# A change to a kernel

A Trainium2 kernel in Tile for eight cores. Each change is traced through the code before it is run; then its result is given, and at the end why.

## The inputs

From the reference program:

~~~python
D_MODEL = 1024
BATCH = 1
SEQ = 1024
DEPTH = 1
CHUNK = 64
MIX_WIDTH = D_MODEL
CONV_WIDTH = MIX_WIDTH // 2
POOL_WIDTH = MIX_WIDTH - CONV_WIDTH
CONV_HEADS = 8
CONV_K = 3
POOL_WINDOWS = (2, 4, 8, 16)
POOL_GROUPS = len(POOL_WINDOWS)
POOL_GROUP_WIDTH = POOL_WIDTH // POOL_GROUPS
IN_PROJ_WIDTH = 3 * CONV_WIDTH + POOL_WIDTH
D_FF = 4 * D_MODEL
EPS = 1e-6
kernel_name = "hybrid_shortconv_multipool_block"
_drawn_inputs = setup_float32
def setup_float32(seed: int = 0) -> dict:
    key = jax.random.key(0)
    ks = jax.random.split(key, 12)
    f32 = jnp.float32
    x = jax.random.normal(ks[0], (BATCH, SEQ, D_MODEL), f32)
    norm_mix_g = 1.0 + 0.05 * jax.random.normal(ks[1], (DEPTH, D_MODEL), f32)
    w_in = jax.random.normal(ks[2], (DEPTH, D_MODEL, IN_PROJ_WIDTH), f32) * D_MODEL ** -0.5
    conv_w = jax.random.normal(ks[3], (DEPTH, CONV_K, CONV_WIDTH), f32) * CONV_K ** -0.5
    pool_w = jax.random.normal(ks[4], (DEPTH, POOL_GROUPS, POOL_GROUP_WIDTH, POOL_GROUP_WIDTH), f32) * POOL_GROUP_WIDTH ** -0.5
    pool_scale = 1.0 + 0.1 * jax.random.normal(ks[5], (DEPTH, POOL_WIDTH), f32)
    w_out = jax.random.normal(ks[6], (DEPTH, MIX_WIDTH, D_MODEL), f32) * MIX_WIDTH ** -0.5
    norm_mlp_g = 1.0 + 0.05 * jax.random.normal(ks[7], (DEPTH, D_MODEL), f32)
    w_ff1 = jax.random.normal(ks[8], (DEPTH, D_MODEL, D_FF), f32) * D_MODEL ** -0.5
    w_ff2 = jax.random.normal(ks[9], (DEPTH, D_FF, D_MODEL), f32) * D_FF ** -0.5
    norm_final_g = 1.0 + 0.05 * jax.random.normal(ks[10], (D_MODEL,), f32)
    return {"x": x, "norm_mix_g": norm_mix_g, "w_in": w_in, "conv_w": conv_w,
            "pool_w": pool_w, "pool_scale": pool_scale, "w_out": w_out,
            "norm_mlp_g": norm_mlp_g, "w_ff1": w_ff1, "w_ff2": w_ff2,
            "norm_final_g": norm_final_g}
def setup_float32(seed=0):
    import zlib
    import numpy as np
    out = dict(_drawn_inputs(seed))
    spreads = {}
    factors = {}
    for name, (base, spread) in spreads.items():
        noise = np.random.default_rng([zlib.crc32(name.encode()), seed]).standard_normal(out[name].shape)
        drawn = base * np.exp(spread * noise) if base else spread * noise
        out[name] = __import__('jax').numpy.asarray(drawn.astype(out[name].dtype))
    for name, factor in factors.items():
        out[name] = (out[name] * factor).astype(out[name].dtype)
    return out
def setup_inputs():
    return {k: jnp.asarray(v).astype(jnp.bfloat16) for k, v in setup_float32(0).items()}
~~~

## The kernel

This version passes the check below.

~~~python
import numpy as np
import ml_dtypes
from concourse import mybir, bass
from concourse.libnrt import PhysicalAddress, get_dma_mask_from_physical, logical_to_physical_core_id
from concourse.kernels.custom_comms.operand import remote_transfer, DstId
BF = mybir.dt.bfloat16
F32 = mybir.dt.float32
ACT = mybir.ActivationFunctionType
ALU = mybir.AluOpType
ET = mybir.EngineType
WINDOWS = (2, 4, 8, 16)
EPS = 1e-6
D = 1024
def input_shard_spec():
    return {
        "conv_w": (None, None, "hbm"),
        "pool_w": (None, "hbm", None, None),
        "pool_scale": (None, "hbm"),
        "w_ff1": (None, None, "hbm"),
        "w_ff2": (None, "hbm", None),
    }
def _tables():
    main = np.zeros((8, 128, 512), np.float32)
    halo = np.zeros((8, 32, 544), np.float32)
    for core in range(8):
        half = core % 2
        for b, blk in enumerate((core ^ 1, core)):
            for j in range(16):
                halo[core, b * 16 + j, 512 + b * 16 + j] = 0.0 if blk == 0 else 1.0
            for g in range(2):
                w = WINDOWS[2 * half + g]
                col = (b * 2 + g) * 128
                for t in range(128):
                    cnt = min(blk * 128 + t + 1, w)
                    for s in range(t - w + 1, t + 1):
                        if s >= 0:
                            main[core, s, col + t] += 1.0 / cnt
                        elif blk > 0:
                            halo[core, b * 16 + 16 + s, col + t] += 1.0 / cnt
                    main[core, t, col + t] -= 1.0
    to = lambda a: a.reshape(-1, a.shape[-1]).astype(ml_dtypes.bfloat16)
    sel = (np.arange(128)[:, None] % 32 == np.arange(128)[None, :] % 32).astype(np.float32) / D
    return to(main), to(halo), np.eye(128, dtype=np.float32).astype(ml_dtypes.bfloat16), sel
def kernel(tc, ins, outs):
    nc = tc.nc
    x, w_in, w_out = ins["x"][0], ins["w_in"][0], ins["w_out"][0]
    w_ff1, w_ff2 = ins["w_ff1"][0], ins["w_ff2"][0]
    out = outs[0][0]
    main_np, halo_np, id_np, sel_np = _tables()
    main_t = nc.inline_tensor(main_np, name="tblmain")
    halo_t = nc.inline_tensor(halo_np, name="tblhalo")
    id_t = nc.inline_tensor(id_np, name="tblid")
    sel_t = nc.inline_tensor(sel_np, name="tblsel")
    with (
        tc.sbuf_pool(name="wts", bufs=1) as wp,
        tc.sbuf_pool(name="act", bufs=1) as ap,
        tc.sbuf_pool(name="tmp", bufs=3) as tp,
        tc.psum_pool(name="ps", bufs=8) as pp,
        tc.manual_schedule(engines={ET.PE, ET.Activation, ET.DVE, ET.Pool, ET.SP}),
    ):
        def bank(dtype=F32):
            return pp.tile([128, 512 if dtype == F32 else 1024], dtype, name="bank", tag="bank")
        def sb(shape, dtype, name, pool=ap):
            return pool.tile(shape, dtype, name=name)
        xb = [sb([128, D], BF, f"x{i}") for i in range(2)]
        xh = sb([32, D], BF, "xh")
        xt = sb([128, 4, 256], BF, "xt")
        tbl = sb([128, 512], BF, "tbl")
        htbl = sb([32, 544], BF, "htbl")
        ident = sb([128, 128], BF, "ident")
        sel = sb([128, 128], F32, "sel")
        win = sb([128, 4, 8, 256], BF, "win")
        wout = sb([128, 4, D], BF, "wout")
        wf1 = sb([128, 8, 2048], BF, "wf1")
        wf2 = sb([128, 16, D], BF, "wf2")
        poolw = sb([128, 2, 128], BF, "poolw")
        grow = sb([8, 128], BF, "grow")
        vrow = sb([16, 128], BF, "vrow")
        gfin = sb([128, 256], BF, "gfin")
        warm = sb([128, 512], BF, "warm")
        ones = sb([128, 128], F32, "ones")
        epst = sb([128, 1], F32, "epst")
        scr = sb([128, 1], F32, "scr")
        ssq = sb([128, 3], F32, "ssq")
        def behind(later, earlier):
            tc.add_manual_dep(later.ins, earlier.ins.name,
                              mybir.DependencyInfo(mybir.DependencyClass.Sync, mybir.DependencyReason.DATA), reason="pace")
        nc.vector.memset(warm[:], 0.0)
        nc.vector.memset(epst[:], EPS)
        nc.vector.memset(ssq[:], 1.0)
        nc.vector.memset(ones[:], 1.0)
        diag = sb([128, 260], F32, "diag")
        nc.gpsimd.memset(diag[:], 0.0)
        nc.scalar.dma_start(out=ident[:], in_=id_t[:, :])
        nc.gpsimd.dma_start(out=grow[:], in_=ins["norm_mix_g"][0].rearrange("(k p) -> k p", p=128))
        w1r = w_ff1.rearrange("(k p) f -> p k f", p=128)
        w2r = w_ff2.rearrange("(k p) c -> p k c", p=128)
        def load1(i):
            ks, fs = slice(4 * (i % 2), 4 * (i % 2) + 4), slice(256 * (i // 2), 256 * (i // 2) + 256)
            return nc.sync.dma_start(out=wf1[:, ks, fs], in_=w1r[:, ks, fs])
        w_in_r = w_in.rearrange("(k p) c -> p k c", p=128)
        for arm in tc.SwitchCoreId([ET.SP, ET.Activation, ET.Pool]):
            own = arm.logical % 8
            peer = own ^ 1
            half = own % 2
            def in_cols(seg):
                return w_in_r[:, :, half * 256 + seg * 512:half * 256 + seg * 512 + 256]
            for c, eng in ((0, nc.sync), (512, nc.scalar)):
                eng.dma_start(out=xb[0][:, c:c + 512], in_=x[peer * 128:peer * 128 + 128, c:c + 512])
            nc.scalar.dma_start(out=xb[1][:], in_=x[own * 128:own * 128 + 128, :])
            for b, blk in enumerate((peer, own)):
                h0 = (blk * 128 + 1008) % 1024
                nc.gpsimd.dma_start(out=xh[b * 16:b * 16 + 16, :], in_=x[h0:h0 + 16, :])
            nc.gpsimd.dma_start(out=htbl[:], in_=halo_t[own * 32:own * 32 + 32, :])
            for k in (0, 4):
                nc.sync.dma_start(out=win[:, 3, k:k + 4], in_=in_cols(3)[:, k:k + 4])
            nc.sync.dma_start(out=win[:, 0], in_=in_cols(0))
            nc.sync.dma_start(out=win[:, 2], in_=in_cols(2))
            nc.sync.dma_start(out=tbl[:], in_=main_t[own * 128:own * 128 + 128, :])
            nc.sync.dma_start(out=win[:, 1], in_=in_cols(1))
            for i in range(2):
                nc.sync.dma_start(out=wout[:, 2 * i:2 * i + 2, :],
                                  in_=w_out[half * 256 + i * 512:half * 256 + i * 512 + 256, :].rearrange("(e p) c -> p e c", p=128))
            load1(0)
            for q in range(4):
                nc.sync.dma_start(out=xt[32 * q:32 * q + 32],
                                  in_=x[own * 128:own * 128 + 128, 256 * q:256 * q + 256].rearrange("(i t) c -> t i c", t=32))
        nc.gpsimd.dma_start(out=vrow[0:8], in_=ins["norm_mlp_g"][0].rearrange("(k p) -> k p", p=128))
        nc.gpsimd.dma_start(out=vrow[8:10], in_=ins["pool_scale"][0].rearrange("(g p) -> g p", p=128))
        nc.gpsimd.dma_start(out=vrow[10:16], in_=ins["conv_w"][0].rearrange("k (c p) -> (k c) p", p=128))
        nc.gpsimd.dma_start(out=poolw[:], in_=ins["pool_w"][0].rearrange("g c d -> c g d"))
        big = []
        for i in range(1, 16):
            big.append(load1(i))
            if i == 9:
                nc.sync.dma_start(out=sel[:], in_=sel_t[:, :])
                for q in range(4):
                    nc.sync.dma_start(out=gfin[32 * q:32 * q + 32, :],
                                      in_=ins["norm_final_g"][256 * q:256 * q + 256].unsqueeze(0).broadcast_to([32, 256]))
        for i in range(16):
            big.append(nc.sync.dma_start(out=wf2[:, i, :], in_=w2r[:, i, :]))
        for i in range(3, len(big)):
            behind(big[i], big[i - 3])
        recv1 = sb([128, 4, 256], BF, "recv1")
        x2Tp = sb([128, 8, 128], BF, "x2Tp")
        recv2 = sb([128, 4, 256], BF, "recv2")
        gat = sb([128, 8, D], BF, "gat")
        flat = lambda a: a.rearrange("p a b -> p (a b)")
        with tc.collective(
            replica_groups=[list(range(8))],
            shared_outs=[recv1[:], x2Tp[:], recv2[:], gat[:]],
            sems=9,
        ) as cx:
            s1a, s1b, s2, s3a, s3b, *sg = cx.sems
            def to_peer(src, dst, sem):
                for arm in tc.SwitchCoreId([ET.Pool]):
                    rank = arm.logical % 8
                    base = arm.logical - rank
                    pa = PhysicalAddress.from_phys(logical_to_physical_core_id(base + (rank ^ 1), arm.node_id_4))
                    cx.remote_dma_fused([remote_transfer(
                        dst_ids=[DstId(rid=pa.rid, pnc=pa.pnc)], dma_engine_mask=0xFFFF,
                        remote_sem=sem.sem, src=src, dst=dst)])
            wps = bank()
            def warm_up(n):
                for _ in range(n):
                    nc.tensor.matmul(wps[:], lhsT=warm[:, 0:128], rhs=warm[:], start=True, stop=True)
            nc.scalar.activation(out=scr[:], in_=epst[:], func=ACT.Sqrt)
            warm_up(5)
            f_gmix = sb([128, 8], F32, "f_gmix")
            f_vec = sb([128, 16], F32, "f_vec")
            f_gmlp, f_psc = f_vec[:, 0:8], f_vec[:, 8:10]
            f_cw = lambda k, c: f_vec[:, 10 + 2 * k + c:11 + 2 * k + c]
            pvec = bank(BF)
            nc.tensor.transpose(pvec[:, 0:8], grow[:], ident[0:8, 0:8])
            nc.vector.tensor_copy(out=f_gmix[:], in_=pvec[:, 0:8])
            xT = sb([128, 8, 2, 130], BF, "xT")
            xTh = sb([128, 8, 32], BF, "xTh")
            def evac_T(pt, n, k0, k1, dst):
                nc.vector.tensor_tensor(out=dst, in0=pt, in1=f_gmix[:, k0:k1].unsqueeze(2).broadcast_to([128, k1 - k0, n]), op=ALU.mult)
            for b in range(2):
                pt = bank(BF)
                for k in range(8):
                    nc.tensor.transpose(pt[:, k * 128:(k + 1) * 128], xb[b][:, k * 128:(k + 1) * 128], ident[:])
                v = pt[:].rearrange("p (k n) -> p k n", k=8)
                for k in (0, 4):
                    evac_T(v[:, k:k + 4, :], 128, k, k + 4, xT[:, k:k + 4, b, 2:130])
                sq = tp.tile([128, D], BF, name="sq")
                nc.scalar.activation(out=sq[:], in_=xb[b][:], func=ACT.Square, accum_out=ssq[:, b:b + 1])
            pt = bank(BF)
            for k in range(8):
                nc.tensor.transpose(pt[:, k * 32:(k + 1) * 32], xh[:, k * 128:(k + 1) * 128], htbl[:, 512:544])
            evac_T(pt[:, 0:256].rearrange("p (k n) -> p k n", k=8), 32, 0, 8, xTh[:])
            nc.tensor.transpose(pvec[:, 8:24], vrow[:], ident[0:16, 0:16])
            sq = tp.tile([128, D], BF, name="sq")
            nc.scalar.activation(out=sq[0:32, :], in_=xh[:], func=ACT.Square, accum_out=ssq[0:32, 2:3])
            nc.gpsimd.tensor_copy(out=xT[:, :, :, 0:2], in_=xTh[:].rearrange("p k (b n) -> p k b n", b=2)[:, :, :, 14:16])
            sr = sb([128, 3], F32, "sr")
            rr = sb([128, 3], F32, "rr")
            nc.scalar.activation(out=sr[:], in_=ssq[:], func=ACT.Sqrt, scale=1.0 / D, bias=epst[:])
            nc.vector.reciprocal(out=rr[:], in_=sr[:])
            for b in range(2):
                nc.vector.tensor_scalar(out=diag[:, b * 130 + 2:b * 130 + 130], in0=ident[:], scalar1=rr[:, b:b + 1], scalar2=None, op0=ALU.mult)
            nc.vector.tensor_scalar(out=diag[0:32, :].rearrange("p (b n) -> p b n", b=2)[:, :, 0:2],
                                    in0=ident[0:32, 0:32].rearrange("p (b n) -> p b n", b=2)[:, :, 14:16],
                                    scalar1=rr[0:32, 2:3], scalar2=None, op0=ALU.mult)
            nc.vector.tensor_copy(out=f_vec[:], in_=pvec[:, 8:24])
            v_sb = [sb([128, 256], BF, f"v{b}") for b in range(2)]
            vh_sb = sb([32, 256], BF, "vh")
            for b in range(2):
                pv = bank()
                for k in range(8):
                    nc.tensor.matmul(pv[:, 0:256], lhsT=xT[:, k, b, 2:130], rhs=win[:, 3, k, :], start=k == 0, stop=k == 7)
                nc.scalar.activation(out=v_sb[b][:], in_=pv[:, 0:256], func=ACT.Copy, scale=rr[:, b:b + 1])
            def proj(seg, b, lo, n):
                ps = bank()
                for cc in range(2):
                    for k in range(8):
                        nc.tensor.matmul(ps[:, cc * n:cc * n + n], lhsT=win[:, seg, k, cc * 128:(cc + 1) * 128],
                                         rhs=xT[:, k, b, lo:lo + n], start=k == 0, stop=k == 7)
                return ps[:, 0:2 * n].rearrange("p (c n) -> p c n", c=2)
            rb = sb([128, 260], F32, "rb")
            rb2 = sb([128, 260], F32, "rb2")
            def both(a, b, lo):
                return a[:, b * 130 + lo:b * 130 + 130].unsqueeze(1).broadcast_to([128, 2, 130 - lo])
            yT = [sb([128, 4, 128], BF, f"yT{b}") for b in range(2)]
            hr, a2r = {}, {}
            def do_hr(b, ph):
                hr[b] = sb([128, 2, 130], F32, f"h{b}")
                nc.vector.tensor_tensor(out=hr[b][:], in0=ph, in1=both(rb2, b, 0), op=ALU.mult)
            def do_c(b):
                ps = proj(2, b, 0, 130)
                z = sb([128, 2, 130], F32, f"z{b}")
                nc.vector.tensor_tensor(out=z[:], in0=ps, in1=hr[b][:], op=ALU.mult)
                a0, a1, a2 = (sb([128, 2, 128], F32, f"a{n}{b}") for n in range(3))
                for cc in range(2):
                    nc.vector.tensor_scalar(out=a0[:, cc], in0=z[:, cc, 0:128], scalar1=f_cw(0, cc), scalar2=None, op0=ALU.mult)
                for n, (src, dst) in enumerate(((a0, a1), (a1, a2))):
                    for cc in range(2):
                        nc.vector.scalar_tensor_tensor(out=dst[:, cc], in0=z[:, cc, n + 1:n + 129], scalar=f_cw(n + 1, cc), in1=src[:, cc], op0=ALU.mult, op1=ALU.add)
                a2r[b] = sb([128, 2, 128], F32, f"a2r{b}")
                nc.vector.tensor_tensor(out=a2r[b][:], in0=a2[:], in1=both(rb, b, 2), op=ALU.mult)
            def do_b(b):
                ps = proj(1, b, 2, 128)
                nc.vector.tensor_tensor(out=yT[b][:, 0:2, :], in0=ps, in1=a2r[b][:], op=ALU.mult)
            uT = {}
            def do_u(b):
                pu = bank()
                for g in range(2):
                    c0 = (b * 2 + g) * 128
                    sl = slice(g * 128, g * 128 + 128)
                    nc.tensor.matmul(pu[:, sl], lhsT=v_sb[b][:, sl], rhs=tbl[:, c0:c0 + 128], start=True, stop=False)
                    nc.tensor.matmul(pu[:, sl], lhsT=vh_sb[:, sl], rhs=htbl[:, c0:c0 + 128], start=False, stop=True)
                uT[b] = sb([128, 256], BF, f"u{b}")
                nc.scalar.copy(out=uT[b][:], in_=pu[:, 0:256])
            def do_pool(b):
                pu = bank()
                for g in range(2):
                    sl = slice(g * 128, g * 128 + 128)
                    nc.tensor.matmul(pu[:, sl], lhsT=poolw[:, g, :], rhs=uT[b][:, sl], start=True, stop=True)
                for g in range(2):
                    nc.scalar.activation(out=yT[b][:, 2 + g, :], in_=pu[:, g * 128:g * 128 + 128], func=ACT.Copy, scale=f_psc[:, g:g + 1])
            def out_piece(b, i, ps, c0):
                for n, e in enumerate((2, 3, 0, 1)):
                    for q in range(4):
                        nc.tensor.matmul(ps[32 * q:32 * q + 32, c0:c0 + 256], lhsT=yT[b][:, e, 32 * i:32 * i + 32],
                                         rhs=wout[:, e, 256 * q:256 * q + 256], start=n == 0, stop=n == 3,
                                         tile_position=(0, 32 * q))
            ph = proj(0, 0, 0, 130)
            prb = bank()
            nc.tensor.matmul(prb[:, 0:260], lhsT=ones[:], rhs=diag[:], start=True, stop=True)
            nc.scalar.activation(out=rb2[:], in_=prb[:, 0:260], func=ACT.Square)
            nc.scalar.copy(out=rb[:], in_=prb[:, 0:260])
            do_hr(0, ph)
            pv = bank()
            for k in range(8):
                nc.tensor.matmul(pv[0:32, 0:256], lhsT=xTh[:, k, :], rhs=win[:, 3, k, :], start=k == 0, stop=k == 7)
            nc.scalar.activation(out=vh_sb[:], in_=pv[0:32, 0:256], func=ACT.Copy, scale=rr[0:32, 2:3])
            do_c(0)
            do_u(0)
            do_u(1)
            do_b(0)
            do_pool(0)
            do_hr(1, proj(0, 1, 0, 130))
            part1 = sb([128, 4, 256], BF, "part1")
            def out_peer(h):
                ps = bank()
                for j in range(2):
                    out_piece(0, 2 * h + j, ps, 256 * j)
                nc.scalar.copy(out=flat(part1[:, 2 * h:2 * h + 2, :]), in_=ps[:])
                to_peer(flat(part1[:, 2 * h:2 * h + 2, :]), flat(recv1[:, 2 * h:2 * h + 2, :]), (s1a, s1b)[h])
            out_peer(0)
            do_c(1)
            out_peer(1)
            do_pool(1)
            do_b(1)
            base2 = sb([128, 4, 256], F32, "base2")
            x2b = sb([128, 4, 256], BF, "x2b")
            x2To = sb([128, 8, 128], BF, "x2To")
            x2 = sb([128, 4, 256], F32, "x2")
            hid = [sb([128, 16, 128], BF, f"hid{b}") for b in range(2)]
            def do_base2(h):
                hs = slice(2 * h, 2 * h + 2)
                cx.wait_inc((s1a, s1b)[h], 16, acquire=[flat(recv1[:, hs, :])])
                nc.vector.tensor_tensor(out=flat(base2[:, hs, :]), in0=flat(xt[:, hs, :]), in1=flat(recv1[:, hs, :]), op=ALU.add)
            pso = [bank() for _ in range(4)]
            pt0, pt1 = bank(BF), bank(BF)
            def do_x2b(i):
                nc.vector.tensor_tensor(out=x2b[:, i, :], in0=pso[i][:, 0:256], in1=base2[:, i, :], op=ALU.add)
            def do_T(i, pt, c):
                for j in range(2):
                    nc.tensor.transpose(pt[:, c + j * 128:c + (j + 1) * 128], x2b[:, i, j * 128:(j + 1) * 128], ident[:])
            def x2_evac(i, pt, c):
                nc.vector.tensor_tensor(
                    out=x2To[:].rearrange("p (q j) n -> p j q n", j=2)[:, :, :, 32 * i:32 * i + 32],
                    in0=pt[:, c:c + 256].rearrange("p (j q t) -> p j q t", j=2, q=4),
                    in1=f_gmlp.rearrange("p (q j) -> p j q", j=2).unsqueeze(3).broadcast_to([128, 2, 4, 32]),
                    op=ALU.mult)
            def ff1(b, src, f0, nf, t0, n):
                pf = bank()
                for j in range(nf):
                    for k in range(8):
                        nc.tensor.matmul(pf[:, j * n:(j + 1) * n], lhsT=wf1[:, k, (f0 + j) * 128:(f0 + j + 1) * 128],
                                         rhs=src[:, k, t0:t0 + n], start=k == 0, stop=k == 7)
                relu2(b, pf, f0, nf, t0, n)
            def relu2(b, pf, f0, nf, t0, n):
                rl = tp.tile([128, 512], BF, name="rl")
                nc.scalar.activation(out=rl[:, 0:nf * n], in_=pf[:, 0:nf * n], func=ACT.Relu)
                rv = rl[:, 0:nf * n].rearrange("p (f n) -> p f n", f=nf)
                nc.vector.tensor_tensor(out=hid[b][:, f0:f0 + nf, t0:t0 + n], in0=rv, in1=rv, op=ALU.mult)
            do_base2(0)
            out_piece(1, 0, pso[0], 0)
            do_x2b(0)
            out_piece(1, 1, pso[1], 0)
            do_x2b(1)
            do_T(0, pt0, 0)
            x2_evac(0, pt0, 0)
            out_piece(1, 2, pso[2], 0)
            do_T(1, pt1, 0)
            x2_evac(1, pt1, 0)
            out_piece(1, 3, pso[3], 0)
            do_base2(1)
            do_x2b(2)
            do_x2b(3)
            pf = bank()
            for j in range(8):
                for k in range(8):
                    nc.tensor.matmul(pf[:, j * 64:(j + 1) * 64], lhsT=wf1[:, k, j * 128:(j + 1) * 128],
                                     rhs=x2To[:, k, 0:64], start=k == 0, stop=k == 7)
                if j == 4:
                    pt2 = bank(BF)
                    do_T(2, pt2, 0)
                    do_T(3, pt2, 256)
                    x2_evac(2, pt2, 0)
                    x2_evac(3, pt2, 256)
            to_peer(flat(x2To[:]), flat(x2Tp[:]), s2)
            for i in range(4):
                nc.vector.tensor_tensor(out=x2[:, i, :], in0=pso[i][:, 0:256], in1=base2[:, i, :], op=ALU.add)
            relu2(1, pf, 0, 8, 0, 64)
            ff1(1, x2To, 0, 8, 64, 64)
            ff1(1, x2To, 8, 4, 0, 128)
            ssq2 = sb([128, 4], F32, "ssq2")
            for i in range(4):
                sq = tp.tile([128, D], BF, name="sq")
                nc.scalar.activation(out=sq[:, 0:256], in_=x2[:, i, :], func=ACT.Square, accum_out=ssq2[:, i:i + 1])
            cx.wait_inc(s2, 16, acquire=[flat(x2Tp[:])])
            ff1(0, x2Tp, 0, 4, 0, 128)
            ff1(0, x2Tp, 4, 4, 0, 128)
            pss = bank()
            nc.tensor.matmul(pss[:, 0:4], lhsT=sel[:], rhs=ssq2[:], start=True, stop=True)
            r2t = sb([128, 4], F32, "r2t")
            r2 = sb([128, 4], F32, "r2")
            nc.vector.tensor_scalar(out=r2t[:], in0=pss[:, 0:4], scalar1=EPS, scalar2=None, op0=ALU.add)
            nc.vector.reciprocal(out=r2[:], in_=r2t[:])
            ff1(1, x2To, 12, 4, 0, 128)
            ff1(0, x2Tp, 8, 4, 0, 128)
            ff1(0, x2Tp, 12, 4, 0, 128)
            def ff2_mm(b, i, f, ps, c0=0):
                for q in range(4):
                    nc.tensor.matmul(ps[32 * q:32 * q + 32, c0:c0 + 256], lhsT=hid[b][:, f, 32 * i:32 * i + 32],
                                     rhs=wf2[:, f, 256 * q:256 * q + 256], start=f == 0, stop=f == 15,
                                     tile_position=(0, 32 * q))
            part2 = sb([128, 4, 256], BF, "part2")
            pp2 = [bank() for _ in range(4)]
            for f in range(16):
                for i in range(4):
                    ff2_mm(0, i, f, pp2[i])
            for i in range(4):
                if i % 2 == 0:
                    nc.scalar.copy(out=part2[:, i, :], in_=pp2[i][:, 0:256])
                else:
                    nc.vector.tensor_copy(out=part2[:, i, :], in_=pp2[i][:, 0:256])
                    to_peer(flat(part2[:, i - 1:i + 1, :]), flat(recv2[:, i - 1:i + 1, :]), (s3a, s3b)[i // 2])
            base3 = sb([128, 4, 256], F32, "base3")
            x3 = sb([128, 4, 256], F32, "x3")
            x3g = sb([128, 4, 256], F32, "x3g")
            fin = sb([128, 4, 256], BF, "fin")
            ssq3 = sb([128, 4], F32, "ssq3")
            s3 = sb([128, 4], F32, "s3")
            r3 = sb([128, 4], F32, "r3")
            def do_base3(h):
                cx.wait_inc((s3a, s3b)[h], 16, acquire=[flat(recv2[:, 2 * h:2 * h + 2, :])])
                for i in (2 * h, 2 * h + 1):
                    nc.vector.scalar_tensor_tensor(out=base3[:, i, :], in0=recv2[:, i, :], scalar=r2[:, i:i + 1], in1=x2[:, i, :], op0=ALU.mult, op1=ALU.add)
            def do_x3(i, ps):
                c = slice(i, i + 1)
                nc.vector.scalar_tensor_tensor(out=x3[:, i, :], in0=ps[:, 0:256], scalar=r2[:, c], in1=base3[:, i, :], op0=ALU.mult, op1=ALU.add)
                nc.vector.tensor_tensor(out=x3g[:, i, :], in0=x3[:, i, :], in1=gfin[:], op=ALU.mult)
                sq = tp.tile([128, D], BF, name="sq")
                nc.scalar.activation(out=sq[:, 0:256], in_=x3[:, i, :], func=ACT.Square, accum_out=ssq3[:, c])
            def do_fin(i):
                c = slice(i, i + 1)
                pss = bank()
                for q in range(4):
                    nc.tensor.matmul(pss[32 * q:32 * q + 32, 0:1], lhsT=sel[:, 32 * q:32 * q + 32], rhs=ssq3[:, c], start=True, stop=True,
                                     tile_position=(0, 32 * q))
                nc.scalar.activation(out=s3[:, c], in_=pss[:, 0:1], func=ACT.Sqrt, bias=epst[:])
                nc.vector.reciprocal(out=r3[:, c], in_=s3[:, c])
                nc.vector.tensor_scalar(out=fin[:, i, :], in0=x3g[:, i, :], scalar1=r3[:, c], scalar2=None, op0=ALU.mult)
                for arm in tc.SwitchCoreId([ET.Pool, ET.SP]):
                    rank = arm.logical % 8
                    base = arm.logical - rank
                    dst = logical_to_physical_core_id(base, arm.node_id_4)
                    me = logical_to_physical_core_id(base + rank, arm.node_id_4)
                    pa = PhysicalAddress.from_phys(dst)
                    mask = get_dma_mask_from_physical(me, dst)
                    eng = [e for e in range(16) if mask >> e & 1][:8]
                    cx.remote_dma_fused([remote_transfer(
                        dst_ids=[DstId(rid=pa.rid, pnc=pa.pnc)],
                        dma_engine_mask=sum(1 << e for e in eng[2 * q:2 * q + 2]), remote_sem=sg[i].sem,
                        src=fin[32 * q:32 * q + 32, i, :],
                        dst=gat[32 * i:32 * i + 32, rank, 256 * q:256 * q + 256]) for q in range(4)])
                    if rank == 0:
                        cx.wait_inc(sg[i], 64, acquire=[gat[32 * i:32 * i + 32]])
                        nc.sync.dma_start(out=out.rearrange("(r i t) f -> i t r f", i=4, t=32)[i], in_=gat[32 * i:32 * i + 32])
            for i in range(4):
                ps = bank()
                for f in range(16):
                    ff2_mm(1, i, f, ps)
                    if f == 9 and i > 0:
                        do_fin(i - 1)
                if i == 0:
                    do_base3(0)
                do_x3(i, ps)
                if i == 0:
                    do_base3(1)
            do_fin(3)
~~~

## The check

Each version is built for the chip and then run in the instruction-level simulator with its race detector on. The run must end, and the outputs must be finite and agree with the reference within bounds. A version can fail by a data race, a semaphore race, a deadlock, NaN or inf, wrong values, a read of memory that it has not written, or a refusal by the build. The simulator fills memory that was never written with NaN and refuses most reads of bytes that still belong to an earlier tile. Tile gives a tile its slot at its first write; tiles of one tag take their slots in the order in which the code first writes them, while other ready work may be reordered; a deadlock over slots is found when the kernel is built.

## Change 1, to the kernel above

~~~diff
--- before.py
+++ after.py
@@ -40,6 +40,7 @@
                     main[core, t, col + t] -= 1.0
     to = lambda a: a.reshape(-1, a.shape[-1]).astype(ml_dtypes.bfloat16)
     sel = (np.arange(128)[:, None] % 32 == np.arange(128)[None, :] % 32).astype(np.float32) / D
+    halo = np.tile(halo, (1, 4, 1))
     return to(main), to(halo), np.eye(128, dtype=np.float32).astype(ml_dtypes.bfloat16), sel
 def kernel(tc, ins, outs):
     nc = tc.nc
@@ -63,10 +64,10 @@
         def sb(shape, dtype, name, pool=ap):
             return pool.tile(shape, dtype, name=name)
         xb = [sb([128, D], BF, f"x{i}") for i in range(2)]
-        xh = sb([32, D], BF, "xh")
+        xh = sb([128, D], BF, "xh")
         xt = sb([128, 4, 256], BF, "xt")
         tbl = sb([128, 512], BF, "tbl")
-        htbl = sb([32, 544], BF, "htbl")
+        htbl = sb([128, 544], BF, "htbl")
         ident = sb([128, 128], BF, "ident")
         sel = sb([128, 128], F32, "sel")
         win = sb([128, 4, 8, 256], BF, "win")
@@ -75,7 +76,8 @@
         wf2 = sb([128, 16, D], BF, "wf2")
         poolw = sb([128, 2, 128], BF, "poolw")
         grow = sb([8, 128], BF, "grow")
-        vrow = sb([16, 128], BF, "vrow")
+        vrow = sb([8, 128], BF, "vrow")
+        prow = sb([8, 128], BF, "prow")
         gfin = sb([128, 256], BF, "gfin")
         warm = sb([128, 512], BF, "warm")
         ones = sb([128, 128], F32, "ones")
@@ -87,12 +89,13 @@
                               mybir.DependencyInfo(mybir.DependencyClass.Sync, mybir.DependencyReason.DATA), reason="pace")
         nc.vector.memset(warm[:], 0.0)
         nc.vector.memset(epst[:], EPS)
-        nc.vector.memset(ssq[:], 1.0)
         nc.vector.memset(ones[:], 1.0)
         diag = sb([128, 260], F32, "diag")
         nc.gpsimd.memset(diag[:], 0.0)
         nc.scalar.dma_start(out=ident[:], in_=id_t[:, :])
         nc.gpsimd.dma_start(out=grow[:], in_=ins["norm_mix_g"][0].rearrange("(k p) -> k p", p=128))
+        nc.gpsimd.dma_start(out=vrow[0:2], in_=ins["pool_scale"][0].rearrange("(g p) -> g p", p=128))
+        nc.gpsimd.dma_start(out=vrow[2:8], in_=ins["conv_w"][0].rearrange("k (c p) -> (k c) p", p=128))
         w1r = w_ff1.rearrange("(k p) f -> p k f", p=128)
         w2r = w_ff2.rearrange("(k p) c -> p k c", p=128)
         def load1(i):
@@ -110,8 +113,9 @@
             nc.scalar.dma_start(out=xb[1][:], in_=x[own * 128:own * 128 + 128, :])
             for b, blk in enumerate((peer, own)):
                 h0 = (blk * 128 + 1008) % 1024
-                nc.gpsimd.dma_start(out=xh[b * 16:b * 16 + 16, :], in_=x[h0:h0 + 16, :])
-            nc.gpsimd.dma_start(out=htbl[:], in_=halo_t[own * 32:own * 32 + 32, :])
+                nc.gpsimd.dma_start(out=xh[:].rearrange("(q b t) d -> b q t d", q=4, b=2)[b],
+                                    in_=x[h0:h0 + 16, :].unsqueeze(0).broadcast_to([4, 16, D]))
+            nc.scalar.dma_start(out=htbl[:], in_=halo_t[own * 128:own * 128 + 128, :])
             for k in (0, 4):
                 nc.sync.dma_start(out=win[:, 3, k:k + 4], in_=in_cols(3)[:, k:k + 4])
             nc.sync.dma_start(out=win[:, 0], in_=in_cols(0))
@@ -125,9 +129,7 @@
             for q in range(4):
                 nc.sync.dma_start(out=xt[32 * q:32 * q + 32],
                                   in_=x[own * 128:own * 128 + 128, 256 * q:256 * q + 256].rearrange("(i t) c -> t i c", t=32))
-        nc.gpsimd.dma_start(out=vrow[0:8], in_=ins["norm_mlp_g"][0].rearrange("(k p) -> k p", p=128))
-        nc.gpsimd.dma_start(out=vrow[8:10], in_=ins["pool_scale"][0].rearrange("(g p) -> g p", p=128))
-        nc.gpsimd.dma_start(out=vrow[10:16], in_=ins["conv_w"][0].rearrange("k (c p) -> (k c) p", p=128))
+        nc.gpsimd.dma_start(out=prow[:], in_=ins["norm_mlp_g"][0].rearrange("(k p) -> k p", p=128))
         nc.gpsimd.dma_start(out=poolw[:], in_=ins["pool_w"][0].rearrange("g c d -> c g d"))
         big = []
         for i in range(1, 16):
@@ -167,9 +169,10 @@
             nc.scalar.activation(out=scr[:], in_=epst[:], func=ACT.Sqrt)
             warm_up(5)
             f_gmix = sb([128, 8], F32, "f_gmix")
-            f_vec = sb([128, 16], F32, "f_vec")
-            f_gmlp, f_psc = f_vec[:, 0:8], f_vec[:, 8:10]
-            f_cw = lambda k, c: f_vec[:, 10 + 2 * k + c:11 + 2 * k + c]
+            f_vec = sb([128, 8], F32, "f_vec")
+            f_gmlp = sb([128, 8], F32, "f_gmlp")
+            f_psc = f_vec[:, 0:2]
+            f_cw = lambda k, c: f_vec[:, 2 + 2 * k + c:3 + 2 * k + c]
             pvec = bank(BF)
             nc.tensor.transpose(pvec[:, 0:8], grow[:], ident[0:8, 0:8])
             nc.vector.tensor_copy(out=f_gmix[:], in_=pvec[:, 0:8])
@@ -186,13 +189,21 @@
                     evac_T(v[:, k:k + 4, :], 128, k, k + 4, xT[:, k:k + 4, b, 2:130])
                 sq = tp.tile([128, D], BF, name="sq")
                 nc.scalar.activation(out=sq[:], in_=xb[b][:], func=ACT.Square, accum_out=ssq[:, b:b + 1])
+            v_sb = [sb([128, 256], BF, f"v{b}") for b in range(2)]
+            vh_sb = sb([128, 256], BF, "vh")
+            pv = [bank(), bank()]
+            def do_v(b):
+                for k in range(8):
+                    nc.tensor.matmul(pv[b][:, 0:256], lhsT=xT[:, k, b, 2:130], rhs=win[:, 3, k, :], start=k == 0, stop=k == 7)
+            do_v(0)
             pt = bank(BF)
             for k in range(8):
-                nc.tensor.transpose(pt[:, k * 32:(k + 1) * 32], xh[:, k * 128:(k + 1) * 128], htbl[:, 512:544])
+                nc.tensor.transpose(pt[:, k * 32:(k + 1) * 32], xh[0:32, k * 128:(k + 1) * 128], htbl[0:32, 512:544])
             evac_T(pt[:, 0:256].rearrange("p (k n) -> p k n", k=8), 32, 0, 8, xTh[:])
-            nc.tensor.transpose(pvec[:, 8:24], vrow[:], ident[0:16, 0:16])
+            nc.tensor.transpose(pvec[:, 8:16], vrow[:], ident[0:8, 0:8])
+            do_v(1)
             sq = tp.tile([128, D], BF, name="sq")
-            nc.scalar.activation(out=sq[0:32, :], in_=xh[:], func=ACT.Square, accum_out=ssq[0:32, 2:3])
+            nc.scalar.activation(out=sq[:], in_=xh[:], func=ACT.Square, accum_out=ssq[:, 2:3])
             nc.gpsimd.tensor_copy(out=xT[:, :, :, 0:2], in_=xTh[:].rearrange("p k (b n) -> p k b n", b=2)[:, :, :, 14:16])
             sr = sb([128, 3], F32, "sr")
             rr = sb([128, 3], F32, "rr")
@@ -203,14 +214,9 @@
             nc.vector.tensor_scalar(out=diag[0:32, :].rearrange("p (b n) -> p b n", b=2)[:, :, 0:2],
                                     in0=ident[0:32, 0:32].rearrange("p (b n) -> p b n", b=2)[:, :, 14:16],
                                     scalar1=rr[0:32, 2:3], scalar2=None, op0=ALU.mult)
-            nc.vector.tensor_copy(out=f_vec[:], in_=pvec[:, 8:24])
-            v_sb = [sb([128, 256], BF, f"v{b}") for b in range(2)]
-            vh_sb = sb([32, 256], BF, "vh")
+            nc.vector.tensor_copy(out=f_vec[:], in_=pvec[:, 8:16])
             for b in range(2):
-                pv = bank()
-                for k in range(8):
-                    nc.tensor.matmul(pv[:, 0:256], lhsT=xT[:, k, b, 2:130], rhs=win[:, 3, k, :], start=k == 0, stop=k == 7)
-                nc.scalar.activation(out=v_sb[b][:], in_=pv[:, 0:256], func=ACT.Copy, scale=rr[:, b:b + 1])
+                nc.scalar.activation(out=v_sb[b][:], in_=pv[b][:, 0:256], func=ACT.Copy, scale=rr[:, b:b + 1])
             def proj(seg, b, lo, n):
                 ps = bank()
                 for cc in range(2):
@@ -271,13 +277,18 @@
             nc.scalar.activation(out=rb2[:], in_=prb[:, 0:260], func=ACT.Square)
             nc.scalar.copy(out=rb[:], in_=prb[:, 0:260])
             do_hr(0, ph)
-            pv = bank()
-            for k in range(8):
-                nc.tensor.matmul(pv[0:32, 0:256], lhsT=xTh[:, k, :], rhs=win[:, 3, k, :], start=k == 0, stop=k == 7)
-            nc.scalar.activation(out=vh_sb[:], in_=pv[0:32, 0:256], func=ACT.Copy, scale=rr[0:32, 2:3])
+            pvh = bank()
+            for k in range(2):
+                for q in range(4):
+                    nc.tensor.matmul(pvh[32 * q:32 * q + 32, 0:256], lhsT=xTh[:, 2 * q + k, :], rhs=win[:, 3, 2 * q + k, :],
+                                     start=k == 0, stop=k == 1, tile_position=(0, 32 * q))
+            nc.scalar.activation(out=vh_sb[:], in_=pvh[:, 0:256], func=ACT.Copy, scale=rr[:, 2:3])
             do_c(0)
             do_u(0)
             do_u(1)
+            pg = bank(BF)
+            nc.tensor.transpose(pg[:, 0:8], prow[:], ident[0:8, 0:8])
+            nc.scalar.copy(out=f_gmlp[:], in_=pg[:, 0:8])
             do_b(0)
             do_pool(0)
             do_hr(1, proj(0, 1, 0, 130))
@@ -288,8 +299,8 @@
                     out_piece(0, 2 * h + j, ps, 256 * j)
                 nc.scalar.copy(out=flat(part1[:, 2 * h:2 * h + 2, :]), in_=ps[:])
                 to_peer(flat(part1[:, 2 * h:2 * h + 2, :]), flat(recv1[:, 2 * h:2 * h + 2, :]), (s1a, s1b)[h])
+            do_c(1)
             out_peer(0)
-            do_c(1)
             out_peer(1)
             do_pool(1)
             do_b(1)
@@ -313,7 +324,7 @@
                 nc.vector.tensor_tensor(
                     out=x2To[:].rearrange("p (q j) n -> p j q n", j=2)[:, :, :, 32 * i:32 * i + 32],
                     in0=pt[:, c:c + 256].rearrange("p (j q t) -> p j q t", j=2, q=4),
-                    in1=f_gmlp.rearrange("p (q j) -> p j q", j=2).unsqueeze(3).broadcast_to([128, 2, 4, 32]),
+                    in1=f_gmlp[:].rearrange("p (q j) -> p j q", j=2).unsqueeze(3).broadcast_to([128, 2, 4, 32]),
                     op=ALU.mult)
             def ff1(b, src, f0, nf, t0, n):
                 pf = bank()
~~~

### Trace

1. The hunks, in the diff's order.
- `_tables`: `halo = np.tile(halo, (1, 4, 1))`, so (8,32,544) becomes (8,128,544).
- `xh` and `htbl` grow from 32 to 128 partitions; `vrow` shrinks to 8 rows; `prow` [8,128] is new.
- `nc.vector.memset(ssq[:], 1.0)` is removed. `vrow` loads move earlier, with `pool_scale` in rows 0:2 and `conv_w` in 2:8.
- `xh` is loaded by two broadcast DMAs from GpSimd through a rearranged destination. `htbl` moves to the scalar queue. `prow` takes `norm_mlp_g`.
- `f_vec` becomes [128,8], `f_gmlp` is its own tile, and the `f_psc`/`f_cw` offsets change.
- V projection: `pv` is two banks, and `do_v(0)`/`do_v(1)` surround the halo transposes. The `xh` square covers 128 partitions.
- The halo projection uses `pvh` in four column tiles. A new bank `pg` serves the `prow` transpose.
- `do_c(1)` goes before `out_peer(0)`. `x2_evac` reads `f_gmlp[:]`.

2. Halo table. `to(halo)` reshapes to 8*128 = 1024 rows, and core `own` reads `halo_t[own * 128:own * 128 + 128, :]`. Row 32q+r of that block equals old row r. `htbl[0:32, 512:544]` is therefore the old 32x32 mask and `htbl[:, c0:c0 + 128]` holds four copies. Closed.

3. Halo arithmetic. `pvh[32 * q:32 * q + 32, 0:256]` accumulates k = 0,1 over chunks 2q+k: q=0 takes 0,1, q=1 takes 2,3, q=3 takes 6,7. All eight chunks occur once. Does the missing sum over q change the result? `do_u` contracts `vh_sb[:, sl]` with `htbl[:, c0:c0 + 128]` over 128 partitions, and identical table copies add the four partials. The scale `rr[:, 2:3]` is linear and must be equal in all four quadrants, which holds if `xh` really has four copies.

4. Flags in `pvh`. The order is k=0 for q 0..3, then k=1 for q 0..3. Does the start of q=1 clear the bits of q=0? The Trainium skill's PSUM page limits the clearing to the bank and the 32-partition quadrants written, and each q owns one quadrant. `tile_position=(0, 32 * q)` agrees with the output start partition, and K=128 is a single row tile. Closed.

5. Vector rows. `pool_scale` has 256 values per core, so 2 rows; `conv_w` gives 3*2 = 6. `f_psc = f_vec[:, 0:2]` and `f_cw(2,1)` = column 2+4+1 = 7 fit [128,8]. `nc.tensor.transpose(pvec[:, 8:16], vrow[:], ident[0:8, 0:8])` writes 8 columns and the copy reads `pvec[:, 8:16]`. `prow` is transposed into `pg[:, 0:8]`, copied to `f_gmlp` before any `x2_evac`. The output counts are even bf16 runs from aligned starts. Closed.

6. `ssq` without its memset. Columns 0 and 1 are written on all 128 partitions by `accum_out=ssq[:, b:b + 1]`; column 2 now by `accum_out=ssq[:, 2:3]` over the full `xh`. Sqrt reads only after those. No column lacks a writer, but column 2 takes its contents from all 128 partitions of `xh`.

7. Banks, 8 slots. First writes run `wps`, `pvec`, `pt`, `pt`, `pv[0]`, halo `pt`, `pv[1]`, `ph`: eight. `prb` is the ninth. Can it wait for ever? `wps` ends with `warm_up(5)` and the first two `pt` end with DVE evacuations that need only transposes and `f_gmix`. These precede `prb` on their engines, so a slot frees. `pvh` and `do_c(0)`'s bank find `pv[0]`, `pv[1]`, `pvec` released by ACT and DVE work that needs no later PE write. `pg` is released by `nc.scalar.copy`, which follows two earlier `uT` copies. Closed.

8. `do_c(1)` before `out_peer(0)`. `hr[1]`, `rb` and `f_vec` are complete earlier. `out_peer(0)` needs `yT[0]`, finished by `do_b(0)` and `do_pool(0)`. The semaphores `s1a`, `s1b` keep one 16 increment each, and `wait_inc` remains after both sends. Closed.

9. `xT` columns. `do_v(b)` reads columns 2:130; `nc.gpsimd.tensor_copy(out=xT[:, :, :, 0:2]` writes 0:2. The bytes are disjoint and `proj(..., 0, 130)` comes later through a Tile dependency. Closed.

10. The new `xh` load: `xh[:].rearrange("(q b t) d -> b q t d", q=4, b=2)[b]`. With 1024 elements per row, the dims are q: step 32 rows, count 4; t: step one row, count 16; d: step 1, count 1024. The source `unsqueeze(0).broadcast_to([4, 16, D])` has the same shape, and a repeated source is permitted. Flat addresses for b=0 name partitions 0-15, 32-47, 64-79, 96-111; b=1 names 16-31 and so on. By flat arithmetic all 128 rows are covered once.

11. Is the destination legal? The leading dim is q, and t, a later dim, steps whole partitions. The Trainium skill's DMA page says exactly this: an SBUF-side pattern whose non-leading dim steps partitions has its partition taken from dim 0 only, with later steps applied inside that partition's row. For b=0 only partitions 0, 32, 64, 96 would then be addressed, with 16*2048 = 32768 bytes laid along each one from a 2048-byte tile. Partitions 1-15 get nothing, and neighbouring tiles are overwritten. The exemption for a destination walked through a DGE shape register is not visible in a plain `nc.gpsimd.dma_start`.

12. What reads those bytes? `nc.tensor.transpose(..., xh[0:32, ...], ...)` reads partitions 1-15, and the Square reads all 128. The removed form, `xh[b * 16:b * 16 + 16, :]`, had partitions in dim 0 alone. No other load in the printed code writes the missing rows.

13. Space. `xh`, `htbl` and `vh` keep their bytes per partition; `prow` adds about 256 bytes and `f_gmlp` a few tens. Growth is small. Closed.

14. Weighing. The arithmetic, banks, semaphores and vector rows hold together if `xh` receives four copies. The one fault is the `xh` destination, an operand form the hardware does not address as written. It could surface as a refusal, as unwritten rows read by the transposes, or not at all if the pattern is walked flat. Whether the builder checks it is not in the printed lines. The violated rule is an operand rule fixed at build time, so refusal is the likeliest first surface, ahead of a never-written read. The confidence is moderate.

Verdict before the run: the build refuses it (chance of passing: 42 in 100).

### Result

The version read memory that it had not written, or went out of bounds.

~~~text
concourse.bass_interp.WorkerFailure: Worker process crashed during simulation: 1 (exit code 1), 2 (exit code 1), 3 (exit code 1), 4 (exit code 1), 5 (exit code 1), 6 (exit code 1), 7 (exit code 1), 8 (exit code 1)
Worker 1 raised ValueError: xh_110: access pattern [[32768, 4], [1, 16384]] at element offset 0, with 2-byte elements, spans bytes [0, 32768) of each partition, counted from the tensor's first byte there, but the tensor's bytes there are [0, 2048). On trn2 a run past the end does not wrap into the next partition: it lands on whatever is allocated after the tensor in the same one. Keep the access inside the tensor, or allocate one tensor that covers the whole range
(The other workers' errors are in this exception's `raised`, and on stderr.)
~~~

## Trying a fix

Step 11 found it. In the message, [32768, 4] is dim q, [1, 16384] is t and d merged, and 16384 two-byte elements give 32768 bytes against the 2048 of `xh`. A repair must write each 16-partition block through dim 0; `xt`, `poolw` and `gat` already do.

~~~diff
--- before.py
+++ after.py
@@ -114,6 +114,6 @@
             for b, blk in enumerate((peer, own)):
                 h0 = (blk * 128 + 1008) % 1024
-                nc.gpsimd.dma_start(out=xh[:].rearrange("(q b t) d -> b q t d", q=4, b=2)[b],
-                                    in_=x[h0:h0 + 16, :].unsqueeze(0).broadcast_to([4, 16, D]))
+                for q in range(4):
+                    nc.gpsimd.dma_start(out=xh[32 * q + 16 * b:32 * q + 16 * b + 16, :], in_=x[h0:h0 + 16, :])
             nc.scalar.dma_start(out=htbl[:], in_=halo_t[own * 128:own * 128 + 128, :])
             for k in (0, 4):
~~~

Eight plain copies write the rows 32q + 16b to 32q + 16b + 15, so all 128 partitions of `xh` are written once, inside its 2048 bytes, and the four copies that the halo sum needs exist. Six more loads sit on the Pool queue inside each arm, which adds completions but no space. A second fault could still hide in the reordered bank use or in the four-tile `pvh` group; `out_piece` already uses that same interleaving, so the risk is small. Chance of passing: 90 in 100.

The patched version passed the check.

The run confirms that the eight copies into `xh` keep inside the tile and that the rest of change 1 passes with them; no hunk was tested alone, and the patched version was not run on a chip. The patch cures the fault and keeps the four copies of the halo rows. It gives up the single broadcast load per `b`: each source block is now fetched by four DMAs.

## Why change 1 failed

The rule that decides the case is on the Trainium skill's DMA page: the partition of an SBUF-side pattern comes from dim 0 alone, and later dims step inside that partition's row. Before the change, `xh[b * 16:b * 16 + 16, :]` had its partition step in dim 0 and stayed inside the row, which protected the load.

A run on the chip would go wrong too: the DMA page records that such a pattern builds, runs and puts data in unrelated SBUF bytes (not run for this kernel).

The trace in hindsight. Step 14 went wrong. It said "The violated rule is an operand rule fixed at build time, so refusal is the likeliest first surface", assuming that the builder enforces the rule. The DMA page cited in step 11 says of this form that it builds and runs but mis-addresses, with the vendor compiler rejecting only the plain transposed form. With step 11's overrun, that pointed to an access out of bounds.

Step 14 also kept open that the pattern might be "walked flat", which the same page excludes, so the 42 was too high.

Step 12 rightly named the transposes and the Square as readers of the unwritten partitions, but the run stopped at the DMA itself. Step 14's judgement that the rest holds if `xh` receives four copies agrees with the pass of the patched version.

To carry over. When a DMA's SBUF side is a rearranged view, write out its pattern and check that only dim 0 steps partitions and that the later dims stay within one partition's bytes of the tile; a destination walked through a DGE shape register may step partitions in later dims. Where the later dims merge into one run that passes the tile's bytes in the partition, as t and d did here, a bad access is a likelier forecast than a build refusal.
